# A change to a kernel

A Trainium2 kernel in Tile. Each change is traced through the code before it is run; then its result is given, and at the end why.

## The inputs

From the reference program:

~~~python
D_MODEL = 2048
BATCH = 1
SEQ = 512
DEPTH = 1
PLE_DIM = 256
MIX_WIDTH = D_MODEL
LRU_WIDTH = MIX_WIDTH // 2
LRU_BLOCKS = 16
LRU_BLOCK_DIM = LRU_WIDTH // LRU_BLOCKS
CONV_WIDTH = 4
LRU_C = 8.0
HEAD_DIM = 64
N_HEADS = (MIX_WIDTH - LRU_WIDTH) // HEAD_DIM
N_KV = 4
HEADS_PER_KV = N_HEADS // N_KV
KV_W = N_KV * HEAD_DIM
CMP_LEN = 32
CMP_STRIDE = 16
CMP_HIDDEN = 256
SEL_BLOCK = 64
N_SELECT = 16
N_LOCAL_FORCED = 2
WINDOW = 512
Q_BLOCK = 128
SEL_Q_CHUNK = 32
N_BUCKETS = 32
MAX_DISTANCE = 128
D_FF = 4 * D_MODEL
NORM_EPS = 1e-6
NEG_INF = -1e30
FORCE_SCORE = 1e4
IN_SIZES = (LRU_WIDTH, LRU_WIDTH, N_HEADS * HEAD_DIM, KV_W, KV_W, KV_W, KV_W, KV_W, KV_W, 3 * N_HEADS)
IN_DIM = sum(IN_SIZES)
SPLIT_POINTS = tuple(int(v) for v in np.cumsum(IN_SIZES)[:-1])
kernel_name = "hymba_rglru_nsa_hybrid_layer"
~~~

The reference program's inputs, by name, type and shape:

~~~text
x: float32 [1, 512, 2048]
p: float32 [1, 1, 512, 256]
norm_mix_pre: float32 [1, 2048]
norm_mix_post: float32 [1, 2048]
norm_mlp_pre: float32 [1, 2048]
norm_mlp_post: float32 [1, 2048]
w_in: float32 [1, 2048, 4656]
conv_w: float32 [1, 4, 1024]
conv_b: float32 [1, 1024]
lru_wa: float32 [1, 16, 64, 64]
lru_ba: float32 [1, 16, 64]
lru_wx: float32 [1, 16, 64, 64]
lru_bx: float32 [1, 16, 64]
lru_lambda: float32 [1, 1024]
cmp_pe_k: float32 [1, 32, 64]
cmp_w1_k: float32 [1, 2048, 256]
cmp_w2_k: float32 [1, 256, 64]
cmp_pe_v: float32 [1, 32, 64]
cmp_w1_v: float32 [1, 2048, 256]
cmp_w2_v: float32 [1, 256, 64]
rel_bias: float32 [32, 16]
gnorm_lru: float32 [1, 1024]
gnorm_nsa: float32 [1, 1024]
w_out: float32 [1, 2048, 2048]
mlp_w1: float32 [1, 2048, 8192]
mlp_w2: float32 [1, 8192, 2048]
ple_gate: float32 [1, 2048, 2048]
ple_proj: float32 [1, 256, 2048]
~~~

## The kernel

This version passes the check below. Parts that the changes do not touch are left out, as marked.

~~~python
import math
from contextlib import ExitStack
import numpy as np
import concourse.bass as bass
import concourse.tile as tile
from concourse import mybir
F32 = mybir.dt.float32
F32R = mybir.dt.float32r
AF = mybir.ActivationFunctionType
ALU = mybir.AluOpType
AX = mybir.AxisListType
P = 128
S = 512
D = 2048
KT = D // P
DFF = 8192
LW = 1024
NH = 16
NG = 4
R = 4
HD = 64
NB = 4
NCMP = 31
NBUCK = 32
NEG = -1e30
EPS = 1e-6
FC = 16
NCHUNK = DFF // P // FC
FW = 10
F0, F1, F2 = -11.75, -48, -3
NTAB = 1039
H = S // 2
PRIO = 20000
SL = 0.7
# ... lines 35 to 41 stand in the diff
PA = (-12, -11, -10, -9, -8, -6)
S4 = 4.5
SX = 8.0
WSA = (-3.5, -2.25, -0.75)
GA = (-11, -10, -7, -5, -5, -4, -4, -0.25, 0.75, 1.75, 2.75, 3.75, 4.75, 6, 6.5, 5.75, 7.75, 8.75, 9.25)
GV = (8.75, 9.75, 10.75)
GQ = (-6, -6, -6, -1.5)
QL = 1.0
HA = (-5, 6.5, 7, 12, 17.5, 18.5)
# ... lines 51 to 59 left out
GS = ()
SG = -2
SH = 0.25
GD = 5
GP = (7,)
GH = 6
GL = 11
GO = (-9, -8, -7, -6, -4.5, -3)
GG = (11, 13)
GX = (9, 11.5, 20, 22, 24, 26, 28)
# ... lines 70 to 80 stand in the diff
SB = 32
PP0 = 12
FW1 = 8
GTT = 3
X0 = 6
X1 = 2.5
XS = 0.45
N0 = -7.5
N1 = 0.75
# ... lines 90 to 102 left out
HL = 5
AHEAD = HL - 1
ORDER = (1, 2, 6, 7, 5, 4, 3)
# ... lines 106 to 108 left out
V_MIXPRE, V_MIXPOST, V_MLPPRE, V_MLPPOST = 0, 16, 32, 48
# ... lines 110 to 119 left out
class Strip:
    def __init__(self, src, mm, lo=None):
        self.src, self.mm, self.lo = src, mm, lo
class Build:
    def __init__(self, tc, ctx, A, out):
        self.tc, self.nc, self.ctx, self.A, self.out = tc, tc.nc, ctx, A, out
        self.T, self.hooks, self.strips, self.wait, self.hl, self.cur = {}, {}, [], [], {}, []
        self.now = None
    def pool(self, name, bufs=1, side=None, space=None, ctx=None):
        kw = {"reuse_waits": "tile"}
        if side is not None:
            kw["side"] = side
        if space is not None:
# ... lines 133 to 135 left out
        return (ctx or self.ctx).enter_context(self.tc.tile_pool(name=name, bufs=bufs, **kw))
    def split(self, hi, lo, src, gain=None, eng=None):
        nc = self.nc
        if gain is None:
            nc.scalar.activation(hi, src, AF.Copy)
            (eng or nc.vector).tensor_tensor(lo, src, f32(hi), op=ALU.subtract)
        else:
            nc.scalar.activation(hi, src, AF.Copy, scale=gain)
            nc.vector.scalar_tensor_tensor(lo, src, gain, f32(hi), op0=ALU.mult, op1=ALU.subtract)
    def mm3(self, ps, whi, wlo, ahi, alo, start, stop):
        mm = self.nc.tensor.matmul
        mm(ps, whi, ahi, start=start, stop=False)
        mm(ps, whi, alo, start=False, stop=False)
        mm(ps, wlo, ahi, start=False, stop=stop)
    def at(self, j, fn, *a):
        key = math.floor(4 * j + 0.5)
        assert self.now is None or key > self.now, (key, self.now)
        self.hooks.setdefault(key, []).append((fn, a))
    def fire(self, key):
        self.now = key
        for fn, a in self.hooks.pop(key, []):
            fn(*a)
# ... lines 158 to 161 left out
    def go(self):
        n = len(self.strips)
        j = min(self.hooks) // 4
        while j < n or self.wait or self.hooks:
            self.T["j"] = j
            self.fire(4 * j)
            if 0 <= j + AHEAD < n:
                s = self.strips[j + AHEAD]
                hi = self.wp.tile([P, 512], F32R, tag="shi", name="shi", bufs=HL)
                lo = self.wp.tile([P, 512], F32R, tag="slo", name="slo", bufs=HL)
                self.split(hi, lo, s.src(), eng=s.lo)
                self.hl[j + AHEAD] = (hi, lo)
# ... lines 174 to 177 left out
            for k in range(4):
                if k:
                    self.fire(4 * j + k)
                if 0 <= j < n:
                    self.strips[j].mm(j, k)
            self.hl.pop(j, None)
            j += 1
    def raw_tile(self):
        return self.wp.tile([P, 1024], F32, tag="raw", name="raw", bufs=5)
    def sum_tile(self, name="wsum"):
        return self.wp.tile([P, 1024], F32, tag="wsum", name=name, bufs=3)
    def bank(self, tag="mm"):
# ... lines 190 to 192 left out
        return self.ps.tile([P, S], F32, tag=f"b{b}", name="ps_" + tag, bufs=1)
# ... lines 194 to 196 left out
    def unit(self, shape=(P, 2, 2, H)):
        n = self.T["un"]
        self.T["un"] = n + 1
        return self.unit_y(shape) if n % 24 < 10 else self.unit_x(shape)
    def unit_x(self, shape=(P, 2, 2, H)):
        return self.T["cx"].tile(list(shape), F32R, tag="cx", name="cx", bufs=14)
    def unit_y(self, shape=(P, 2, 2, H)):
        return self.T["cy"].tile(list(shape), F32R, tag="cy", name="cy", bufs=10)
    def z_tile(self, name="z"):
        return self.T["zp"].tile([P, 2, S], F32, tag="z", name=name, bufs=self.T["zb"])
    def add_plain(self, base, src, acts, evict, cond, offs=(-7, -6, -5, -4)):
        q, st = {}, {}
        n = len(src)
        def load(i, c):
            q[i, c] = self.z_tile("zw").rearrange("p a n -> p (a n)") if n == 2 and c and cond == "Rm" else self.raw_tile()
            self.nc.sync.dma_start(q[i, c], src[i][:, c * 1024:(c + 1) * 1024])
        def mms(j, i, s, k):
            if i not in st:
                st[i] = self.bank()
            hi, lo = self.hl[j]
            u = acts[4 * s + k]
            self.mm3(st[i], hi[:, k * P:(k + 1) * P], lo[:, k * P:(k + 1) * P], u[:, 0], u[:, 1],
                     s + k == 0, s == 3 and k == 3)
        def mm(i, s):
            def f(j, k):
                if s == 0:
                    if i == 0:
                        for x in range(n):
                            mms(j + x, x, 0, k)
                else:
                    mms(j, i, s, k)
                if s == 3 and k == 3:
                    self.wait.append((cond, evict, i, st[i], st))
            return f
        for c, oo in enumerate((offs, (-3, 1, 2, 3) if n == 4 else (-5, -4))):
            for i in range(n):
                self.at(base + oo[i], load, i, c)
        for s in range(4):
            for i in range(n):
                self.strips.append(Strip(lambda i=i, s=s: q[i, s // 2][:, (s % 2) * 512:(s % 2 + 1) * 512], mm(i, s)))
    def add_col(self, src, units, evict, lead=FW, extra=()):
        q, st, extra = {}, [], list(extra)
        b, n, step = len(self.strips), src.shape[-1] // 512, 2 if extra else 1
        def load(h):
            q[h] = self.raw_tile()
            self.nc.sync.dma_start(q[h], src[:, h * 1024:(h + 1) * 1024])
        def mm(s):
            def f(j, k):
                if s + k == 0:
                    st.append(self.bank())
                hi, lo = self.hl[j]
                u = units[4 * s + k]
                self.mm3(st[0], hi[:, k * P:(k + 1) * P], lo[:, k * P:(k + 1) * P], u[:, 0], u[:, 1],
                         s + k == 0, s == n - 1 and k == 3)
                if s == n - 1 and k == 3:
                    self.wait.append(("zp", evict, st[0]))
            return f
        for h in range(n // 2):
            self.at(b + 2 * h * step - lead, load, h)
        for s in range(n):
            self.strips.append(Strip(lambda s=s: q[s // 2][:, (s % 2) * 512:(s % 2 + 1) * 512], mm(s)))
            if extra:
                self.strips.append(extra.pop(0))
    def load_a(self, q, src, m, nm):
        r, c = int(nm[0]) - 1, int(nm[1]) - 1
        q[nm] = self.raw_tile()
        self.nc.sync.dma_start(q[nm], src[m + r][:, c * 1024:(c + 1) * 1024])
    def sums(self, q, n, which):
# ... lines 265 to 271 left out
        elif which == 2:
# ... lines 273 to 275 left out
        elif which == 3:
# ... lines 277 to 279 left out
    def add_pair(self, n, q, units, sink, last=False, lo=lambda p: None, extra=()):
        st = {}
        extra = list(extra)
        nk = n // 512
        def mm(p, s):
            def f(j, k):
                if s == 0 and k == 0:
                    if not self.cur:
                        self.cur = [self.bank().rearrange("p (a n) -> p a n", a=2)]
                    self.cur.append(("sn", sink, p, self.cur[0][:, len(self.cur) - 1, :], st))
                hi, lo = self.hl[j]
                u = units[p][2 * s + k // 2]
                self.mm3(self.cur[-1][3], hi[:, k * P:(k + 1) * P], lo[:, k * P:(k + 1) * P], u[:, k % 2, 0, :],
                         u[:, k % 2, 1, :], s + k == 0, s == nk - 1 and k == 3)
                if s == nk - 1 and k == 3 and (len(self.cur) == 3 or last and p == ORDER[-1]):
                    self.wait += self.cur[1:]
                    self.cur = []
            return f
        for p in ORDER:
            for s in range(nk):
                self.strips.append(Strip(lambda p=p, s=s: q[NAME[p]][:, s * 512:(s + 1) * 512], mm(p, s), lo(p)))
                if s == nk - 1 and extra:
                    x = extra.pop(0)
                    if x:
                        self.strips.append(x)
        self.strips.extend(extra)
    def pair_a(self, b, src, m, units, sink, last=False, first=False, offs=None, lo=lambda p: None, extra=()):
        q = {}
        for nm, o in zip(("11", "12", "21", "22"), offs or PA):
            self.at(b + (o // 2 if first else o), self.load_a, q, src, m, nm)
        for o, which in zip(WSA, (1, 2, 3)):
            self.at(b + o, self.sums, q, 1024, which)
        self.at(b + (SX if extra else S4), self.sums, q, 1024, 4)
        self.add_pair(1024, q, units, sink, last, lo, extra)
    def open_z(self, zb):
        T = self.T
# ... lines 316 to 321 left out
    def snap(self, st, nm):
        st[nm] = self.T["sn"].tile([P, H], F32, tag="sn" + nm, name="sn" + nm, bufs=1)
        return st[nm]
    def z_evict(self, p, ps, st, z=None):
        v = self.nc.vector
        if p == 1:
            st["z"] = z if z is not None else self.z_tile()
        z1, z2 = st["z"][:, 0, :], st["z"][:, 1, :]
        if p == 1:
            self.nc.scalar.activation(self.snap(st, "p1"), ps, AF.Copy)
        elif p == 2:
            v.tensor_tensor(z1[:, :H], ps, st["p1"], op=ALU.add)
        elif p == 6:
            v.tensor_tensor(self.snap(st, "u2"), ps, st["p1"], op=ALU.add)
        elif p == 7:
            v.tensor_tensor(self.snap(st, "u3"), ps, st["u2"], op=ALU.add)
        elif p == 5:
            v.tensor_tensor(self.snap(st, "u4"), ps, st["u2"], op=ALU.add)
            v.tensor_tensor(z2[:, H:], ps, st["u3"], op=ALU.add)
        elif p == 4:
            v.tensor_tensor(z2[:, :H], ps, st["u3"], op=ALU.add)
        else:
            v.tensor_tensor(z1[:, H:], ps, st["u4"], op=ALU.add)
        return st["z"] if p == ORDER[-1] else None
    def square_sum(self, m, y, sq):
        self.nc.scalar.activation(sq, y, AF.Square)
        if m == 0:
            self.nc.gpsimd.tensor_tensor(self.msum, sq[:, 0], sq[:, 1], op=ALU.add)
        else:
            for i in range(2):
                self.nc.gpsimd.tensor_tensor(self.msum, self.msum, sq[:, i], op=ALU.add)
    def done(self, p):
        return {2: ((0, slice(0, H)),), 3: ((0, slice(H, S)),), 5: ((1, slice(H, S)),), 4: ((1, slice(0, H)),)}.get(p, ())
    def add_square(self, p, out, a, b, sq, rows):
        for r, c in self.done(p):
            self.nc.vector.tensor_tensor(out[:, r, c], a[:, r, c], b[:, r, c], op=ALU.add)
            self.nc.scalar.activation(sq[:, r, c], out[:, r, c], AF.Square)
        if p == ORDER[-1]:
            rows.extend(sq[:, i] for i in range(2))
    def store(self, dst, src, delay=1):
        self.at(self.now / 4 + delay, lambda: self.nc.scalar.dma_start(dst, src))
    def combo_sum(self, i, Y, t2):
        nc = self.nc
        y11, y12, y21, y22 = Y[0][:, :, :H], Y[0][:, :, H:], Y[1][:, :, :H], Y[1][:, :, H:]
        if i == 1:
            nc.gpsimd.tensor_tensor(y11, y12, y11, op=ALU.subtract)
        elif i == 2:
            nc.vector.tensor_tensor(t2, y22, y11, op=ALU.subtract)
        elif i == 3:
# ... lines 371 to 373 left out
    def combo_split(self, p, Y, t2, u, eng=None):
        y11, y12, y21, y22 = Y[0][:, :, :H], Y[0][:, :, H:], Y[1][:, :, :H], Y[1][:, :, H:]
        src = {1: y11, 2: y21, 6: t2, 7: y12, 5: y11, 3: y22, 4: y21}[p]
        self.split(u[:, :, 0, :], u[:, :, 1, :], src, eng=eng)
    def y_scale(self, e, a, b, i, rb):
        t = self.y[4 * a + i][:, :, b * H:(b + 1) * H]
        e.tensor_tensor(t, t, rb[:, b * H:(b + 1) * H].unsqueeze(1).to_broadcast([P, 2, H]), op=ALU.mult)
    def prep_g(self, p):
        for i in range(4):
            if p in (1, 2):
                self.y_scale(self.nc.gpsimd, p - 1, 1, i, self.T["R"])
            else:
                self.combo_sum(1 if p == 6 else 3, (self.y[i], self.y[4 + i]), None)
    def prep_a(self, ua, p, inside=False, scale=True, lo=None):
        v, g = self.nc.vector, self.nc.gpsimd
        rb = self.T["R"]
# ... lines 390 to 393 left out
        if p == ORDER[-1] and inside:
# ... lines 395 to 408 left out
        for i in range(4):
            if i < 3:
                ready(i + 1)
            self.combo_split(p, Y[i], t2.get(i), ua[p][i], lo)
    def rms_a(self, accs, n, name):
        nc = self.nc
        ps = self.bank("t")
        for t in range(NB):
            for i, a in enumerate(accs):
# ... lines 418 to 425 left out
        nc.vector.tensor_tensor(e, e, v, op=ALU.mult)
        nc.vector.tensor_scalar(e, e, -0.5, 1.5, op0=ALU.mult, op1=ALU.add)
        nc.vector.tensor_tensor(r, e, r0, op=ALU.mult)
        self.T["r" + name] = r
    def rms_b(self, name):
        nc = self.nc
        r = self.T["r" + name]
        ps2 = self.bank("t")
# ... lines 434 to 439 stand in the diff
    def sqrt_table(self):
        self.nc.scalar.activation(self.scrap, self.ones, AF.Sqrt)
    def run(self):
        tc, nc, A = self.tc, self.nc, self.A
        cp = self.cp = self.pool("const")
        self.wp = self.pool("w")
        self.vec = cp.tile([P, V_N], F32, name="vec")
        self.ident = cp.tile([P, P], F32, name="ident")
        self.ones = cp.tile([P, 1], F32, name="ones")
        nc.vector.memset(self.ones, 1.0)
        self.scrap = cp.tile([P, 1], F32, name="scrap")
# ... lines 451 to 458 stand in the diff
        with tc.high_priority(offset=PRIO), tc.manual_schedule():
            self.front()
            self.mid()
            self.back()
            self.go()
            assert not self.cur
            for nm in ("fbctx", "zctx", "snctx", "yctx", "cyctx", "cxctx"):
                self.T[nm].close()
    def open_cy(self, un=0):
        T = self.T
# ... lines 469 to 473 left out
    def open_y(self):
        T = self.T
        T["yctx"] = ExitStack()
        T["y"] = self.pool("y", side=RIGHT, ctx=T["yctx"])
        self.y = [self.y_tile(m) for m in range(KT // 2)]
    def y_tile(self, m, dt=F32):
        return self.T["y"].tile([P, 2, S], dt, tag=f"y{m}", name=f"y{m}", bufs=1)
    def y_row(self, k):
        return self.y[k // 2][:, k % 2]
    def front(self):
        nc, A, T, at = self.nc, self.A, self.T, self.at
        v, g, act, pe = nc.vector, nc.gpsimd, nc.scalar, nc.tensor
        V = self.vec
# ... lines 487 to 491 left out
        up = [self.unit((P, 2, S)) for _ in range(KT)]
        gw = T["x2"].tile([P, KT, P], F32R, name="gw")
# ... lines 494 to 496 left out
        xs = self.y_row
        def load_x(k):
            nc.sync.dma_start(xs(k), A["xT"][:, k, :])
# ... lines 500 to 506 left out
        def split_gate():
            src = T["graw"][:, :768].rearrange("p (k n) -> p k n", n=48)
            act.activation(gw[:, :, 0:48], src, AF.Copy)
            v.tensor_tensor(gw[:, :, 64:112], src, f32(gw[:, :, 0:48]), op=ALU.subtract)
        def x_step(k):
            gain = V[:, V_MIXPRE + k:V_MIXPRE + k + 1]
            self.split(up[k][:, 0], up[k][:, 1], xs(k), gain=gain)
        def x_square(k):
            sq = self.msum if k == 0 else T["x2"].tile([P, S], F32, tag="sq", name="sq", bufs=3)
            act.activation(sq, xs(k), AF.Square)
            if k == KT - 1:
                sq_last.append(sq)
            elif k:
                g.tensor_tensor(self.msum, self.msum, sq, op=ALU.add)
        def v_mm(j, q):
# ... lines 522 to 524 left out
            hi, lo = self.hl[j]
            u = up[j]
            t = slice(q * P, (q + 1) * P)
            pe.matmul(vps[q], u[:, 0, t], hi, start=j == 0, stop=False)
            pe.matmul(vps[q], u[:, 0, t], lo, start=False, stop=False)
            pe.matmul(vps[q], u[:, 1, t], hi, start=False, stop=j == KT - 1)
            if q == 3:
                for x in range(2):
                    pe.matmul(gps[0], gw[:, j, :], u[:, x], start=j + x == 0, stop=j + x == KT)
                if j == KT - 1:
# ... lines 535 to 537 left out
        def v_evict(t):
            o = self.T["zp"].tile([P, 8, P], F32R, tag="z", name="vvo", bufs=self.T["zb"])
            src = vps[t].rearrange("p (b d) -> p b d", d=HD)
            rc = T["ra"][:, t:t + 1]
            act.activation(o[:, :, :HD], src, AF.Copy, scale=rc)
            v.scalar_tensor_tensor(o[:, :, HD:], src, rc, f32(o[:, :, :HD]), op0=ALU.mult, op1=ALU.subtract)
            self.store(self.vv_d[t], f32(o))
        def gate_evict():
            T["gt"] = self.sum_tile("gt")
            v.tensor_tensor(rev(T["gt"][:, :S]), gps[0], T["R"], op=ALU.mult)
            at(T["j"] + GTT, gate_t)
        def gate_t():
# ... lines 550 to 555 left out
            act.activation(self.gate, self.gate, AF.Sigmoid)
# ... lines 557 to 561 left out
        for i in range(8):
# ... lines 563 to 565 left out
            for k in (2 * i + 1, 2 * i + 2):
                if k < KT:
# ... lines 568 to 571 left out
        for k in range(KT):
            at(-3.75 + XS * (k - 1) if k else -5, x_step, k)
            at(XQ + XS * (k - 1), x_square, k)
            self.strips.append(Strip(lambda k=k: wv[k - k % 2][:, (k % 2) * 512:(k % 2 + 1) * 512], v_mm))
        at(4, self.softplus)
        at(X0 - 0.25, self.sqrt_table)
        at(X0, lambda: self.rms_a([self.msum] + sq_last, D, "a"))
        at(X0 + X1, self.rms_b, "a")
        def post_prep():
# ... lines 581 to 587 left out
            self.gatec = keep.tile([P, NB, NH], F32, name="gatec")
# ... lines 589 to 604 left out
        def proj(nm, r, st):
            def f(ps):
                if r == 0:
                    st.append(self.z_tile())
                v.tensor_tensor(st[0][:, r], ps, T["Ra"], op=ALU.mult)
                if r and nm in mt:
                    self.store(self.z_d[zr[nm]:zr[nm] + 2].rearrange("a p n -> p a n"), st[0])
                elif r:
                    T["lz", nm] = st[0]
            return f
        for nm in order:
            b = pos[nm] = len(self.strips)
            m = mt[nm] if nm in mt else 8 + 2 * nm
            extra = self.compress(int(nm[1]), b) if nm in ("k0", "k1") else []
            st = []
            for r in range(2):
                self.add_col(A["w_in"][m + r], up, proj(nm, r, st), extra=extra[4 * r:4 * r + 4])
# ... lines 622 to 630 left out
        at(end + 0.5, self.sqrt_table)
        at(end + 0.75, lambda: self.rms_a([self.msum], LW, "l"))
        at(end + 2, self.rms_b, "l")
    def bias_load(self, o):
        nc, A = self.nc, self.A
        n = min(S, NTAB - S * o)
        t = self.T["oh", o] = self.T["bp"].tile([P, 528], F32, tag="oh", name="oh", bufs=3)
        nc.vector.memset(t[NBUCK:NBUCK + 1, 512:512 + NH], NEG)
        nc.sync.dma_start(t[:NBUCK, 512:512 + NH], A["rel_bias"])
        nc.sync.dma_start(t[:NBUCK + 1, :n], A["onehot"][:, S * o:S * o + n])
    def bias_table(self, o):
        nc = self.nc
        n = min(S, NTAB - S * o)
        t = self.T["oh", o]
        ps = self.bank("s")
        nc.tensor.matmul(ps[:NH, :n], t[:NBUCK + 1, 512:512 + NH], t[:NBUCK + 1, :n], start=True, stop=True)
        nc.scalar.activation(t[:NH, :n], ps[:NH, :n], AF.Copy, scale=-1.0)
        self.store(self.bv_d[:, S * o:S * o + n], t[:NH, :n])
    def bias_ap(self, h, off, step, rows):
        t = self.bv_d
        return bass.AP(tensor=t.tensor, offset=t.offset + h * NTAB + off, ap=[[step, rows], [1, S]])
# ... lines 652 to 674 left out
    def lru_tile(self, i, j):
        nc, A, V = self.nc, self.A, self.vec
        v, g, act = nc.vector, nc.gpsimd, nc.scalar
        t = {}
        def tl(nm, shape=(P, S)):
            t[nm] = self.lp.tile(list(shape), F32, tag=nm, name="l_" + nm, bufs=1)
            return t[nm]
        def tr(nm, shape=(P, S)):
            return tl(nm, shape).bitcast(F32R)
        def col(o):
            return V[:, o + i:o + i + 1]
        def g1():
            raw = tl("raw", (P, 2, P))
            for x, nm in enumerate(("lru_wa", "lru_wx")):
# ... lines 689 to 743 left out
        for o, fn in zip(LT, (g1, v2, a3, g2, v4, p5, a6, a7, b7, g7, v8, a9, v10, a12, g13)):
            self.at(j + o, fn)
    def open_compress(self):
        nc, A, T = self.nc, self.A, self.T
# ... lines 748 to 757 left out
    def compress(self, kv, b):
        nc, A, at = self.nc, self.A, self.at
        v, act, pe = nc.vector, nc.scalar, nc.tensor
        N = NG * NCMP
        q, bb, T = {}, {}, {}
        def load(i):
# ... lines 764 to 770 left out
        def block(i):
            bh, bl = (self.kp.tile([P, 4, NG, NCMP], F32R, tag=x, name=x, bufs=2) for x in ("bh", "bl"))
            bb[i] = bh, bl
            for x in range(4):
                j = 4 * i + x
                src = T["ck"][:, :, 2 * j:2 * j + 16 * (NCMP - 1) + 1:16]
# ... lines 777 to 779 left out
        def mm(s):
            def f(j, k):
                if k % 2:
                    return
                if s + k == 0:
                    T["ph"] = self.bank("s")
                hi, lo = self.hl[j]
                bh, bl = bb[s // 2]
                x = (2 * s + k // 2) % 4
                lh, ll = bh[:, x].rearrange("p g n -> p (g n)"), bl[:, x].rearrange("p g n -> p (g n)")
                sl = slice(k * P, k * P + 256)
                o = T["ph"][:N, :256]
                pe.matmul(o, lh, hi[:, sl], start=s + k == 0, stop=False)
                pe.matmul(o, lh, lo[:, sl], start=False, stop=False)
                pe.matmul(o, ll, hi[:, sl], start=False, stop=s == 7 and k == 2)
# ... lines 795 to 835 left out
        for o, fn in zip((17, 19, 21), (gelu, turn, second)):
# ... lines 837 to 839 left out
        nc, A, T, at = self.nc, self.A, self.T, self.at
# ... lines 841 to 844 left out
            def f(ps):
                if m % 2 == 0:
                    T["y1z"] = self.z_tile()
                v.tensor_tensor(T["y1z"][:, m % 2], ps, T["Rl"], op=ALU.mult)
                if m % 2:
                    self.store(self.y1_d[m - 1:m + 1].rearrange("a p n -> p a n"), T["y1z"])
# ... lines 851 to 895 left out
            def f(ps):
                y, l = self.y_row(m), yl[m - m % 2][:, m % 2]
                v.tensor_tensor(y, ps, T["Rn"], op=ALU.mult)
                v.tensor_tensor(y, y, l, op=ALU.add)
                act.activation(self.msum if m == 0 else l, y, AF.Square)
                if m >= KT - 2:
                    sq_last.append(l)
                elif m:
                    v.tensor_tensor(self.msum, self.msum, l, op=ALU.add)
# ... lines 905 to 921 left out
        for s, _, fn in sorted(todo, key=lambda x: x[:2]):
            self.at(j0 + rate * s, fn)
        self.at(j0 + rate * max(x[0] for x in todo) + BK, lambda: self.use_banks(mm=(0, 1, 2, 3, 4, 5), t=(6, 7)))
    def group(self, g, B, add):
        nc, T = self.nc, self.T
# ... lines 927 to 933 left out
        def load():
# ... lines 935 to 951 left out
        def q_hi(h):
            Q[h] = al("q", dt=F32R, bufs=4)
# ... lines 954 to 957 left out
        def k_hi():
            t["kh"], t["kl"] = (al(nm, (P, 2, S), F32R, bufs=2) for nm in ("kh", "kl"))
# ... lines 960 to 962 left out
        def kc_hi():
            for r in range(R):
                act.activation(self.kcd[:, 0, r, cols[r]], self.kcT[:, g, :], AF.Copy)
        def kc_lo():
            for r in range(R):
                v.tensor_tensor(self.kcd[:, 1, r, cols[r]], self.kcT[:, g, :], f32(self.kcd[:, 0, r, cols[r]]),
                                op=ALU.subtract)
        def vc_hi():
            for r in range(R):
                act.activation(self.vcb[rows[r], r, :HD], self.vct[rows[r], g, :], AF.Copy)
        def vc_lo():
            for r in range(R):
                v.tensor_tensor(self.vcb[rows[r], r, HD:], self.vct[rows[r], g, :], f32(self.vcb[rows[r], r, :HD]),
                                op=ALU.subtract)
        def c_score():
            psc = t["psc"] = self.bank("t")
            for r in range(R):
                mm(psc, self.kcd[:, 0, r, :], Q[r], start=r == 0, stop=False)
                mm(psc, self.kcd[:, 1, r, :], Q[r], start=False, stop=r == R - 1)
# ... lines 982 to 987 left out
        def c_min():
# ... lines 989 to 992 left out
            v.tensor_tensor(t["pc"], v3, cs[:, 0, :].unsqueeze(2).to_broadcast([P, 16, 32]), op=ALU.subtract)
        def c_exp():
            act.activation(t["pc"], t["pc"], AF.Exp, scale=-1.0)
        def c_sum():
# ... lines 997 to 999 left out
            c1 = cs.rearrange("p (t r) -> p t r", r=R)
            v.tensor_tensor(c1, c1, self.gatec[:, :, 4 * g:4 * g + 4], op=ALU.mult)
        def c_norm():
            po.tensor_tensor(t["pc"], t["pc"], t["cs"][:, 1, :].unsqueeze(2).to_broadcast([P, 16, 32]), op=ALU.mult)
# ... lines 1004 to 1013 left out
        for o, fn in zip(GA, (load, load_cmp, q_turn, k_hi, kc_hi, k_lo, kc_lo, c_score, c_bias, c_turn, c_min, c_exp, c_sum,
                              vc_hi, vc_lo, c_norm, c_back, c_hi, c_lo)):
            add(B + o, fn)
        for n in range(3):
            add(B + GV[n], lambda n=n: load_v(n))
        for r in range(R):
# ... lines 1020 to 1023 left out
    def al_tile(self, tag, shape=(P, S), dt=F32, bufs=1):
        return self.al.tile(list(shape), dt, tag=tag, name="al_" + tag, bufs=bufs)
    def ar_tile(self, tag, shape=(P, S), dt=F32, bufs=1):
        return self.ar.tile(list(shape), dt, tag=tag, name="ar_" + tag, bufs=bufs)
    def head(self, g, r, B, add, t, Q):
        nc, T = self.nc, self.T
# ... lines 1030 to 1033 left out
        PP, X, st = {}, {}, {}
        def load_tb():
            X["tb"] = al("tb", bufs=2)
            nc.sync.dma_start(X["tb"], self.bias_ap(h, 0, 1, P))
        def score(qt):
            if qt == 0:
                st["mn"], st["sm"] = (ar("st" + x, (P, NB, 2), bufs=3) for x in "ms")
# ... lines 1041 to 1055 left out
        def bias(qt):
            n = S - qt * P
            for b in range(2):
                PP[qt, b] = al(f"P{qt}", (P, n), bufs=4)
# ... lines 1060 to 1083 left out
        def hi(x):
            b, kt = TURNS[x]
            pt = X["pt", x]
            if kt == 1:
                X["p3", b] = al("p3", (P, P), bufs=2)
                act.activation(X["p3", b], pt[:, 3 * P:], AF.Copy)
            n = S - (kt % 2) * P
            X["hl", x] = al("ph", dt=F32R, bufs=3)[:, :n], al("pl", dt=F32R, bufs=3)[:, :n]
            act.activation(X["hl", x][0], pt[:, :n], AF.Copy)
        def lo(x):
            a, b = X["hl", x]
            v.tensor_tensor(b, X["pt", x][:, :S - (TURNS[x][1] % 2) * P], f32(a), op=ALU.subtract)
        def pv(x):
            b, kt = TURNS[x]
            po, vv = X["po"], t["vv", kt]
            for y in X["hl", x]:
                if kt == 2:
                    for c in range(2):
                        mm(po[:, :2 * P], vv[:, 0, c, :], y[:, 2 * P * c:2 * P * c + 2 * P], start=False,
                           stop=c == 1 and y is X["hl", x][1])
# ... lines 1104 to 1112 left out
        mine, other = slice(64 * e, 64 * e + 64), slice(64 * (1 - e), 64 * (1 - e) + 64)
# ... lines 1114 to 1123 left out
        def square():
            X["sq"] = self.msum if i == 0 else self.sum_tile("sq")[:, :S] if i == 7 else ar("om")
            act.activation(X["sq"], T["ot"], AF.Square)
        def square_sum():
# ... lines 1128 to 1132 left out
            if i == 7:
                T["osq"].append(X["sq"])
            elif i:
                pool.tensor_tensor(self.msum, self.msum, X["sq"], op=ALU.add)
        for o, fn in zip(HA, (load_tb, total, norm, pv_c, out_a, out_b)):
            add(B + o, fn)
        for qt in range(NB):
            for o, fn in zip((HSC, HBI, HEX), (score, bias, exp)):
                add(B + o[qt], lambda fn=fn, qt=qt: fn(qt))
        for x in range(5):
            for o, fn in zip((HTU, HHI, HLO, HPV), (turn, hi, lo, pv)):
                add(B + o[x], lambda fn=fn, x=x: fn(x))
# ... lines 1145 to 1152 left out
    def add_ple(self, strips, cond):
        nc = self.nc
        q = {}
        b = len(self.strips)
        def load(i):
            q[i] = self.raw_tile()[:, :512]
            nc.sync.dma_start(q[i], self.A["ple_proj"][i])
        def mm(i):
            ps = []
            def f(j, k):
                if k % 2 == 0:
                    ps.append(self.bank())
                hi, lo = self.hl[j]
                u = self.T["pu"]
                for x in range(2) if k % 2 == 0 else ():
                    sl = slice((k + x) * P, (k + x + 1) * P)
                    self.mm3(ps[-1], hi[:, sl], lo[:, sl], u[x][:, 0], u[x][:, 1], x == 0, x == 1)
                if k == 3:
                    self.wait.append((cond, out, i, ps))
            return f
        def out(i, ps):
            t = self.sum_tile("ppo")
            for x in range(2):
                nc.scalar.activation(t[:, x * S:(x + 1) * S], ps[x], AF.Copy)
# ... lines 1177 to 1183 stand in the diff
        v, g, act = nc.vector, nc.gpsimd, nc.scalar
        V = self.vec
        b0 = len(self.strips)
        at(b0 - 7, self.ple_units)
        self.add_ple(range(PLE1), "j")
        up, sq_last = [], []
        def open_back():
            self.flush()
            T["ylctx"].close()
            self.open_z(2)
            up.extend(self.unit((P, 2, S)) for _ in range(KT))
        def ro():
            self.rms_a([self.msum] + T["ysq"], D, "o")
        xs = self.y_row
        def x_tile():
            return T["x2"].tile([P, 2, S], F32, tag="xt", name="xt", bufs=2)
        def load_x(k):
            t = x_tile() if k % 8 < 4 else self.z_tile("xz")
            nc.sync.dma_start(t, A["xT"][:, k:k + 2, :])
            T["xt", k], T["xt", k + 1] = t[:, 0], t[:, 1]
        def h1_a(k):
            (g if k % 2 else v).tensor_tensor(xs(k), xs(k), T["Ro"], op=ALU.mult)
        def h1_b(k):
            y = xs(k)
            v.scalar_tensor_tensor(y, y, V[:, V_MIXPOST + k:V_MIXPOST + k + 1], T["xt", k], op0=ALU.mult, op1=ALU.add)
            act.activation(up[k][:, 0], y, AF.Copy, scale=V[:, V_MLPPRE + k:V_MLPPRE + k + 1])
            self.store(self.h1_d[k], y)
        def h1_c(k):
            y = xs(k)
            v.scalar_tensor_tensor(up[k][:, 1], y, V[:, V_MLPPRE + k:V_MLPPRE + k + 1], f32(up[k][:, 0]),
                                   op0=ALU.mult, op1=ALU.subtract)
            act.activation(self.msum if k == 0 else T["xt", k], y, AF.Square)
        def h1_d(k):
            xt = T["xt", k]
            if k == KT - 1:
                sq_last.append(xt)
            elif k:
                g.tensor_tensor(self.msum, self.msum, xt, op=ALU.add)
        def h1_e(k):
            act.activation(xs(k), xs(k), AF.Copy, scale=V[:, V_MLPPRE + k:V_MLPPRE + k + 1])
        def h1_at(k):
            return b0 + max(HO, SL * (k - 3) + HO)
        def plain_a(m0):
            def f(i, ps, st):
                if i % 2 == 0:
                    st["z"] = x_tile()
                t = st["z"][:, i % 2]
                v.tensor_tensor(t, ps, T["Rm"], op=ALU.mult)
                v.scalar_tensor_tensor(t, t, 0.0, t, op0=ALU.max, op1=ALU.mult)
                if i % 2:
                    self.store(self.f_d[m0 + i - 1:m0 + i + 1].rearrange("a p n -> p a n"), st["z"])
            return f
        def sink_a(m):
            def f(p, ps, st):
                z = self.z_evict(p, ps, st)
                if z is not None:
                    zf = z.rearrange("p a n -> p (a n)")
                    v.scalar_tensor_tensor(zf, zf, 0.0, zf, op0=ALU.max, op1=ALU.mult)
                    self.store(self.f_d[m:m + 2].rearrange("a p n -> p a n"), z)
            return f
        def open_fb():
            T["x2ctx"].close()
            T["fbctx"] = ExitStack()
            T["fb"] = self.pool("fb", side=RIGHT, ctx=T["fbctx"])
        bk = len(self.strips)
        at(b0, open_back)
        at(b0 + 0.25, self.sqrt_table)
# ... lines 1251 to 1254 left out
        self.add_plain(bk, [A["mlp_w1"][m] for m in range(4)], up, plain_a(0), "Rm", (-8.5, -7.5, -6.5, -5.5))
        if NPL > 4:
            self.add_plain(bk + 16, [A["mlp_w1"][m] for m in range(4, NPL)], up, plain_a(4), "Rm", (-7, -6))
        for k in range(KT):
# ... lines 1259 to 1261 left out
            for i, fn in enumerate((h1_a, h1_b, h1_c, h1_d)):
                at(h1_at(k) + i, fn, k)
        at(bk + RMT, self.sqrt_table)
        at(bk + RMT, lambda: self.rms_a([self.msum] + sq_last, D, "m"))
        at(bk + RMT + 1.25, self.rms_b, "m")
        ua = {}
        b = len(self.strips)
        for m in range(NPL, DFF // P, 2):
            self.pair_a(b, A["mlp_w1"], m, ua, sink_a(m), first=m == NPL and NPL == 4, offs=WO if m == NPL and NPL > 4 else None, last=m == DFF // P - 2)
            b += 14
        for p, j in zip(ORDER, PMG):
            at(bk + j, self.prep_g, p)
        for p, j in zip(ORDER, PMX):
            at(bk + j, self.prep_a, ua, p, True)
        at(bk + 28.5, open_fb)
        base = len(self.strips)
# ... lines 1278 to 1286 left out
        def open_out():
            self.flush()
            self.y = [self.y_tile(m) for m in range(KT // 2)]
        def out_b(c, m, ps):
            y = self.y_row(m)
            if c == 0:
                act.activation(y, ps, AF.Copy)
            else:
                v.tensor_tensor(y, ps, y, op=ALU.add)
# ... lines 1296 to 1305 stand in the diff
            def load(h):
                q[h] = self.raw_tile()
                nc.sync.dma_start(q[h], A["mlp_w2"][c, m][:, h * 1024:(h + 1) * 1024])
            def mm(s):
                def f(j, k):
                    if s + k == 0:
                        st.append(self.bank())
                    hi, lo = self.hl[j]
                    u = ub[c][4 * s + k]
                    self.mm3(st[0], hi[:, k * P:(k + 1) * P], lo[:, k * P:(k + 1) * P], u[:, 0], u[:, 1],
                             s + k == 0, s == 3 and k == 3)
                    if s == 3 and k == 3:
                        self.wait.append(("j", out_b, c, m, st[0]))
                return f
            for h in range(2):
                at(b + 2 * h - FW, load, h)
            for s in range(4):
                self.strips.append(Strip(lambda s=s: q[s // 2][:, (s % 2) * 512:(s % 2 + 1) * 512], mm(s)))
        at(base, open_out)
        at(base, sq_last.clear)
        for c in range(NCHUNK):
            cb = len(self.strips)
            for k in range(FC):
                o = F0 + 0.5 * k if c == 0 else F1 + 4 * k if k < 8 else F2 + 0.4 * (k - 8)
                if k % 2 == 0:
                    at(cb + o - (4 if c == 0 or k < 14 else 0.5), load_f, c, k)
                at(cb + o, prep_b, c, k)
            for m in range(KT):
                add_full(c, m)
        last = len(self.strips)
        ug = []
        T["h"] = {}
# ... lines 1338 to 1435 stand in the diff
    n = np.maximum(n, 0)
    nf = np.maximum(n, 1).astype(np.float32)
    large = 16 + (np.log(nf / np.float32(16)) / np.float32(math.log(8.0)) * np.float32(16)).astype(np.int32)
    return np.where(n < 16, n, np.minimum(large, 31))
def _onehot():
    dist = S - 1 - np.arange(NTAB)
    b = np.where(dist >= 0, _bucket(dist), NBUCK)
    return (np.arange(NBUCK + 1)[:, None] == b[None, :]).astype(np.float32)
def _tiles(w):
    k, n = w.shape
# ... lines 1446 to 1448 left out
def layout(i):
    A = {}
    A["xT"] = i["x"][0].T.reshape(KT, P, S).transpose(1, 0, 2)
# ... lines 1452 to 1472 left out
    A["w_gate"] = w[:, base + 6 * kv:].reshape(KT, P, 48).transpose(1, 0, 2).reshape(P, KT * 48)
# ... lines 1474 to 1477 left out
        A[n] = b.reshape(P, 1024)
    A["cmp_pe"] = np.stack([i[n][0].reshape(16, P).T for n in ("cmp_pe_k", "cmp_pe_v")], axis=1)
    for n in ("cmp_w1_k", "cmp_w1_v"):
        A[n] = i[n][0].reshape(16, P, 256).transpose(1, 0, 2).reshape(P, 16 * 256)
# ... lines 1482 to 1488 left out
    A["ple_gate"] = _tiles(i["ple_gate"][0])
# ... lines 1490 to 1494 left out
def build(nc, A):
    out = nc.dram_tensor("out_dram", (P, KT, S), F32, kind="ExternalOutput").ap()
    args = {n: nc.dram_tensor(f"in_{n}_dram", a.shape, mybir.dt.from_np(a.dtype), kind="ExternalInput").ap()
# ... lines 1498 to 1504 left out
    A = {n: np.ascontiguousarray(a) for n, a in layout({k: np.asarray(v) for k, v in inputs.items()}).items()}
# ... lines 1506 to 1510 left out
~~~

## The check

Each version is built for the chip and then run in the instruction-level simulator with its race detector on. The run must end, and the outputs must be finite and agree with the reference within bounds. A version can fail by a data race, a semaphore race, a deadlock, NaN or inf, wrong values, a read of memory that it has not written, or a refusal by the build. The simulator fills memory that was never written with NaN and refuses most reads of bytes that still belong to an earlier tile. Tile gives a tile its slot at its first write; tiles of one tag take their slots in the order in which the code first writes them, while other ready work may be reordered; a deadlock over slots is found when the kernel is built.

## Change 1, to the kernel above

~~~diff
--- before.py
+++ after.py
@@ -35,7 +35,6 @@
 RMT = 11.5
 WO = (-12, -11, -10, -9, -7, -5)
 NPL = 6
-NPG = 6
 G6 = (-7, -6)
 G4 = 21
 LT = (0, 1, 2, 2.75, 3, 4.5, 5, 5.5, 6, 6, 6.75, 8, 8.5, 9.5, 10.5)
@@ -70,11 +69,12 @@
 RO0 = 1.75
 RO1 = 0.5
 HO = 2.75
-RF0 = 1.75
-RF1 = 0.5
+RF0 = 0.75
+RF1 = 0.75
+GT8 = (1.75, 2.75, 4, 4.25, 4.75, 8.5, 10.5, 12.25)
 SF = 0.7
 PMG = (13.5, 15, 18, 20)
-PLE1 = 5
+PLE1 = 4
 BK = -0.5
 XQ = -3.75
 GT = -3.75
@@ -434,6 +434,9 @@
         for t in range(NB):
             nc.tensor.matmul(ps2[:, t * P:(t + 1) * P], r[:, t:t + 1].to_broadcast([P, P]), self.ident,
                              start=True, stop=True)
+        if name in self.direct:
+            self.T["R"] = self.T["R" + name] = ps2
+            return
         rb = self.rl if name == "l" else self.cp.tile([P, S], F32, tag="rb", name="rb" + name, bufs=1)
         nc.scalar.activation(rb, ps2, AF.Copy)
         self.T["R"] = self.T["R" + name] = rb
@@ -451,8 +454,9 @@
         self.msum = cp.tile([P, S], F32, name="msum")
         self.ps = self.pool("ps", space=bass.MemoryType.PSUM)
         self.rings = {}
+        self.direct = ("f",)
         dp = self.pool("dram", space=bass.MemoryType.DRAM)
-        for nm, shape in (("bv_d", [NH, NTAB]), ("z_d", [16, P, S]), ("y1_d", [KT, P, S]), ("h1_d", [KT, P, S]), ("h2_d", [KT, P, S]),
+        for nm, shape in (("bv_d", [NH, NTAB]), ("z_d", [16, P, S]), ("y1_d", [KT, P, S]), ("h1_d", [KT, P, S]),
                           ("f_d", [DFF // P, P, S]), ("pp_d", [KT, P, S])):
             setattr(self, nm, dp.tile(shape, F32, name=nm))
         self.vv_d = dp.tile([NB, P, 8, P], F32, name="vv_d")
@@ -1177,7 +1181,7 @@
             nc.sync.dma_start(self.pp_d[2 * i:2 * i + 2].rearrange("a p n -> p a n"),
                               t.rearrange("p (a n) -> p a n", a=2))
         for x, i in enumerate(strips):
-            self.at(b - 8 + x, load, i)
+            self.at(b - 8 + x if x < 3 else b - 4.75, load, i)
             self.strips.append(Strip(lambda i=i: q[i], mm(i)))
     def back(self):
         nc, A, T, at = self.nc, self.A, self.T, self.at
@@ -1296,10 +1300,10 @@
             if c == NCHUNK - 1:
                 sq = self.msum if m == 0 else self.sum_tile("fsq")[:, :S]
                 act.activation(sq, y, AF.Square)
-                if m >= KT - 2:
+                if m == KT - 1:
                     sq_last.append(sq)
                 elif m:
-                    g.tensor_tensor(self.msum, self.msum, sq, op=ALU.add)
+                    v.tensor_tensor(self.msum, self.msum, sq, op=ALU.add)
         def add_full(c, m):
             q, st = {}, []
             b = len(self.strips)
@@ -1338,98 +1342,71 @@
         at(last - 8, self.ple_units)
         self.add_ple(range(PLE1, 8), "j")
         bg = len(self.strips)
-        def load_h(k, n):
-            if n == 4:
-                t = fb_tile("hy").rearrange("p a b n -> p (a b) n")
+        def fb_tile(name):
+            return T["fb"].tile([P, 2, 2, S], F32, tag="fy", name=name, bufs=1)
+        def load_h(i, n):
+            if n == 2:
+                w = fb_tile("hy")
+                t = [w[:, 0], w[:, 1]]
+                nc.sync.dma_start(w.rearrange("p a b n -> p (a b) n"), self.h1_d[2 * i:2 * i + 4].rearrange("a p n -> p a n"))
             else:
-                t = self.z_tile("hz")
-            nc.sync.dma_start(t, self.h1_d[k:k + n].rearrange("a p n -> p a n"))
-            for i in range(n):
-                T["h"][k + i] = t[:, i, :]
-        def h2_a(k):
+                t = [self.z_tile("hz")]
+                nc.sync.dma_start(t[0], self.h1_d[2 * i:2 * i + 2].rearrange("a p n -> p a n"))
+            for a in range(n):
+                T["h"][i + a] = t[a]
+        def h2_k(k):
             y = xs(k)
-            (g if k % 2 else v).tensor_tensor(y, y, T["Rf"], op=ALU.mult)
-        def h2_b(k):
-            y = xs(k)
-            v.scalar_tensor_tensor(y, y, V[:, V_MLPPOST + k:V_MLPPOST + k + 1], T["h"][k], op0=ALU.mult, op1=ALU.add)
+            v.scalar_tensor_tensor(y, y, V[:, V_MLPPOST + k:V_MLPPOST + k + 1], T["h"][k // 2][:, k % 2], op0=ALU.mult, op1=ALU.add)
             ug.append(self.unit((P, 2, S)))
             act.activation(ug[k][:, 0], y, AF.Copy)
-        def h2_c(k):
+        def h2_a(i):
+            y, r = self.y[i], T["Rf"]
+            if i == 0:
+                for a in range(2):
+                    v.tensor_tensor(y[:, a], y[:, a], r, op=ALU.mult)
+                    h2_k(a)
+            else:
+                v.tensor_tensor(y, y, r.unsqueeze(1).to_broadcast([P, 2, S]), op=ALU.mult)
+                h2_k(2 * i)
+                h2_k(2 * i + 1)
+        def h2_lo(k):
             v.tensor_tensor(ug[k][:, 1], xs(k), f32(ug[k][:, 0]), op=ALU.subtract)
-            if k % 2:
-                self.store(self.h2_d[k - 1:k + 1].rearrange("a p n -> p a n"), self.y[k // 2])
-        def fb_tile(name):
-            return T["fb"].tile([P, 2, 2, S], F32, tag="fy", name=name, bufs=1)
-        def load_ph(m):
-            if m == 2:
-                t = T["ph", m] = self.z_tile("pz"), self.z_tile("pz")
-            else:
-                t = fb_tile("pz")
-                t = T["ph", m] = t[:, 0], t[:, 1]
-            for x, src in zip(t, (self.pp_d, self.h2_d)):
-                nc.sync.dma_start(x, src[m:m + 2].rearrange("a p n -> p a n"))
-        def plain_g(i, ps, st, m0=0):
-            i += m0
-            pp, h = T["ph", i - i % 2]
-            o = pp[:, i % 2]
+        def load_pp(i):
+            t = T["pp", i] = self.z_tile("pz")
+            nc.sync.dma_start(t, self.pp_d[2 * i:2 * i + 2].rearrange("a p n -> p a n"))
+        def gate_out(m, ps):
+            o, y = T["pp", m // 2][:, m % 2], xs(m)
             t = T["fb"].tile([P, S], F32, tag="t2", name="og", bufs=1)
-            act.activation(t, ps, AF.Sigmoid)
-            g.tensor_tensor(o, o, t, op=ALU.mult)
-            g.tensor_tensor(o, o, h[:, i % 2], op=ALU.add)
-            if i % 2:
-                self.store(self.out[:, i - 1:i + 1, :], pp, GD)
-        def g_sink(m):
-            def f(p, ps, st):
-                z = self.z_evict(p, ps, st)
-                if m < KT - 2:
-                    parts = [(r, slice(0, S)) for r in range(2)] if z is not None else []
-                else:
-                    parts = self.done({2: 0, 7: 2}.get(p, p))
-                if not parts:
-                    return
-                (pp, h), zz = T["ph", m], st["z"]
-                for r, c in parts:
-                    o = zz[:, r, c]
-                    act.activation(o, o, AF.Sigmoid)
-                    v.tensor_tensor(o, o, pp[:, r, c], op=ALU.mult)
-                    v.tensor_tensor(o, o, h[:, r, c], op=ALU.add)
-                if m < KT - 2:
-                    self.store(self.out[:, m:m + 2, :], z, 2)
-                elif p == 4:
-                    nc.sync.dma_start(self.out[:, m + 1, :], zz[:, 1])
-                elif p in (2, 3, 7):
-                    nc.sync.dma_start(self.out[:, m, c], o)
-            return f
-        at(last - 14, load_h, 0, 4)
+            for c in (slice(0, S),) if m < KT - 1 else (slice(0, H), slice(H, S)):
+                act.activation(t[:, c], ps[:, c], AF.Sigmoid)
+                v.tensor_tensor(o[:, c], o[:, c], t[:, c], op=ALU.mult)
+                v.tensor_tensor(o[:, c], o[:, c], y[:, c], op=ALU.add)
+                if m == KT - 1:
+                    nc.sync.dma_start(self.out[:, m, c], o[:, c])
+            if m == KT - 2:
+                nc.sync.dma_start(self.out[:, m, :], o)
+            elif m % 2 and m < KT - 1:
+                self.store(self.out[:, m - 1:m + 1, :], T["pp", m // 2])
+        at(last - 14, load_h, 0, 2)
+        at(last - 11, load_h, 2, 1)
+        at(last - 9, load_h, 3, 1)
         at(last, self.flush)
-        at(last, self.sqrt_table)
+        at(last + 0.25, self.sqrt_table)
         at(last + RF0, lambda: self.rms_a([self.msum] + sq_last, D, "f"))
         at(last + RF0 + RF1, self.rms_b, "f")
-        for k in range(4, 8, 2):
-            at(last, load_h, k, 2)
-        for k in range(KT):
-            for i, fn in enumerate((h2_a, h2_b, h2_c)):
-                at(max(last + RF0 + RF1 + 0.25, bg + SF * (k - 3) + SG) + i * SH, fn, k)
-        at(bg + 0.25, load_h, 8, 4)
-        at(bg + 3, load_h, 12, 2)
-        at(bg + 5, load_h, 14, 2)
-        self.add_plain(bg, [A["ple_gate"][m] for m in range(4)], ug, plain_g, "Rf", (-12, -11, -10, -7))
-        if NPG > 4:
-            self.add_plain(bg + 16, [A["ple_gate"][m] for m in range(4, NPG)], ug,
-                           lambda i, ps, st: plain_g(i, ps, st, 4), "Rf", G6)
-            at(bg + G4, load_ph, 4)
-        ue = {}
-        at(bg + GL, load_ph, 0)
-        at(bg + GL + 1, load_ph, 2)
-        for m in range(NPG, KT, 2):
-            b = len(self.strips)
-            self.pair_a(b, A["ple_gate"], m, ue, g_sink(m), last=m == KT - 2, offs=GO if m == NPG else None,
-                        lo=lambda p, m=m: g if p in GP and m == NPG else None)
-            at(b + GH, load_ph, m)
-        for p, j in zip(ORDER, GX):
-            at(bg + j, self.prep_a, ue, p, True, False, g if p in GS else None)
-        for p, j in zip(ORDER[2:4], GG):
-            at(bg + j, self.prep_g, p)
+        for i in range(KT // 2):
+            j = last + GT8[i]
+            for o, fn, k in zip((0, 0.5, 0.75), (h2_a, h2_lo, h2_lo), (i, 2 * i, 2 * i + 1)):
+                at(j + o, fn, k)
+        at(last + GT8[1] + 1.5, load_h, 4, 2)
+        at(last + GT8[2] + 1.5, load_h, 6, 1)
+        at(last + GT8[3] + 1.5, load_h, 7, 1)
+        self.add_plain(bg, [A["ple_gate"][m] for m in range(4)], ug, lambda i, ps, st: gate_out(i, ps), "Rf",
+                       (-8.5, -7.75, -6.75, -5.75))
+        for m in range(4, KT):
+            self.add_col(A["ple_gate"][m], ug, lambda ps, m=m: gate_out(m, ps), 8)
+        for i in range(KT // 2):
+            at(bg + (10, 11, 16.5)[i] if i < 3 else bg + 8 * i - 4, load_pp, i)
 def T_close(T, nm):
     return lambda: T[nm].close()
 def _bucket(n):
~~~

### Trace

**Step 1, the hunks in order.**
- Constants: `NPG` goes, RF0/RF1 become 0.75/0.75, `GT8` appears, `PLE1` goes 5 to 4. This moves strips between the two `add_ple` calls.
- `rms_b`: for a name in `self.direct`, the PSUM bank `ps2` itself becomes `T["R"]` and `T["Rf"]`, with no copy to `rb`.
- `run`: `self.direct = ("f",)`; the DRAM tile `h2_d` goes.
- `add_ple`: loads with x >= 3 move to `b - 4.75` (tag `raw`, 5 slots).
- `out_b`: only m = 15 enters `sq_last`; `msum` adds move from GpSimd to VectorE.
- Tail: the paired gate (`pair_a`, `g_sink`, `prep_a`) is replaced by a plain gate: `add_plain` for m 0..3 and `add_col` for m 4..15. `load_h`, `h2_a`, `h2_lo`, `load_pp` and `gate_out` touch tags `z`, `fy`, `t2`, the units, and `y`.

**Step 2, `Rf` in PSUM.** Does any illegal engine read it? `h2_a` is its only printed consumer, all on `v`: `v.tensor_tensor(y, y, r.unsqueeze(1)...)`. It has one PSUM input, which the Trainium skill's PSUM page allows VectorE; the GpSimd branch `(g if k % 2 else v)` is deleted. The four matmuls fill disjoint 128-column ranges. A later `start=True` clears bits and not data, so all four blocks remain. The last printed ring setting is `mm=(0, 1, 2, 3, 4, 5), t=(6, 7)`; `rms_a` and `rms_b` take one t bank each and no later printed code takes another. Any later ring change is left out. Within those lines the bank is not retaken.

**Step 3, sums of squares.** Is m = 14 lost? `elif m:` now adds it, and m = 15 enters `sq_last`. `at(last, self.flush)` stands before `rms_a` at last+0.75. All sixteen are counted.

**Step 4, raw ring in the tail.** A strip is split at j = strip - 4, which ends its read. With times relative to `last`, loads run: m15 -14, -12; pT (`ple_units`) -8; ple4..7 -8, -7, -6, -4.75; gate (bg = last+4) -4.5, -3.75, -2.75, -1.75; second halves +1, +5, +6, +7; then m=4 at +12, +14. With five slots, one is free for each load once every tile five or more places earlier has been read. For ple7 at -4.75 these reach to m15's second half, read by -5. Gate 0 at -4.5 needs pT's tile, read at -5. Gate 1 at -3.75 needs ple4, read at -4. The +1 load needs ple7, read at -1; +5 needs gate 0, read at +4; +12 needs gate 3, read at +7. Every printed load comes after its release.

**Step 5, tail units.** Are `ug` halves written before the gate's matmuls are traced? First strip, j = last+4, reads ug[0..3]: i=0 at 1.75 with lo at 2.25 and 2.5; i=1 at 2.75 with lo at 3.25 and 3.5. s=1 at last+8 reads ug[4..7]: the lo of i=3 is at 4.75 and 5. s=2 at last+12 reads ug[8..11]: i=5 at 8.5, lo by 9.25. s=3 at last+16 reads ug[12..15]: i=7 at 12.25, lo by 13. All are in time.

**Step 6, `gate_out` operands.** m=0 is queued at strip bg+12, and `load_pp` 0 is at bg+10. m=4 ends at bg+19 with `load_pp` 2 at bg+16.5. m=14 ends at bg+59 with `load_pp` 7 at bg+52. Under cond "Rf" and "zp" both keys exist by then, as far as printed lines show. Names are bound before use.

**Step 7, the other effect of `PLE1`.** The same constant sits in `back`: `self.add_ple(range(PLE1), "j")`, with `b0` taken before it and `bk = len(self.strips)` after it. So `bk` was b0+5 and is now b0+4. Do the producers of `up` move with `bk`? `h1_at(k)` returns `b0 + max(HO, SL * (k - 3) + HO)`, tied to b0, with HO = 2.75 unchanged. Each k runs `at(h1_at(k) + i, fn, k)` for i = 0..3.

For k = 0..3 the maximum is HO:
- `h1_a` b0+2.75
- `h1_b` b0+3.75, writes `up[k][:, 0]`
- `h1_c` b0+4.75, writes `up[k][:, 1]`

**Step 8, the reader.** `self.add_plain(bk, [A["mlp_w1"][m] for m in range(4)], up, ...)` puts its first strip at bk. That strip runs `mms(j + x, x, 0, k)` with `u = acts[4 * s + k]`, and `mm3` takes `u[:, 0]` and `u[:, 1]`. Before the change j = b0+5, after 4.75: safe by a quarter strip. Now j = b0+4.

`go` does `fire(4 * j)`, then for k = 0 calls `strips[j].mm(j, 0)`, and only at k = 3 calls `self.fire(4 * j + 3)`, which holds key 4(b0+4)+3 = b0+4.75.

- k=0: reads `up[0][:, 1]`, not yet written.
- k=1 (4.25): reads `up[1][:, 1]`, not yet written.
- k=2 (4.5): reads `up[2][:, 1]`, not yet written.
- k=3 (4.75): the hook fires first, so `up[3]` is sound.

**Step 9, can anything close it?** The hi halves at 3.75 are in time. `up.extend(self.unit(...))` in `open_back` only makes tiles and writes nothing. `h1_c` is the only printed writer of the lo halves. The lines left out before the loop cannot change `i` or `h1_at`. Dependency tracking can order a read only after writes already traced; for these matmuls the write comes later, as a write after a read. The matmul thus meets bytes of a unit slot that this tile has not written: an earlier tile's bytes, or never-written ones.

Later trips hold: s=1 at b0+8 needs up[7][:, 1], written at 2.75 + 2.8 + 2, about b0+7.5. s=2 at b0+12 needs up[11], about 10.25. s=3 at b0+16 needs up[15], about 13.25.

**Step 10, raw ring at the start of `back`.** The plain loads at b0-3.5, -2.5 and -1.5 follow the splits at -4, -3 and -2. The preceding users are left out, so the earliest entries cannot be fully settled.

**Step 11, weighing.** The redesigned tail traces cleanly. The fault lies at the first MLP strip: moving `bk` one strip earlier makes three low halves be read before `h1_c` writes them, on every schedule, since it is fixed by trace order. NaN or wrong values could only follow from that read. The forecast is a refused read of unwritten or stale bytes.

Verdict before the run: it reads memory that it has not written, or goes out of bounds (chance of passing: 7 in 100).

### Result

The version read memory that it had not written, or went out of bounds.

~~~text
RuntimeError: Attempt to read data for sbuf tensor cy_7373 (id: 1290) accessed memory that's potentially conflicting with
  - al_tb_6106 (line 1029, 
~~~

## Trying a fix

Steps 7 to 9 found this fault. The refused tile `cy_7373` is likely a unit of `up`: its slot still holds bytes of `al_tb_6106`, an attention tile from the `al_tile` line 1029. The message is cut after that line number. The repair must trace `h1_c` for k = 0 to 2 before strip `bk`.

~~~diff
--- before.py
+++ after.py
@@ -1264,6 +1264,6 @@
                 at(h1_at(k - 7) + 3.75, load_x, k)
             at(max(h1_at(k) + GE, b0 + GE0), h1_e, k)
-            for i, fn in enumerate((h1_a, h1_b, h1_c, h1_d)):
-                at(h1_at(k) + i, fn, k)
+            for o, fn in zip((0, 1, 1.25, 3), (h1_a, h1_b, h1_c, h1_d)):
+                at(h1_at(k) + o, fn, k)
         at(bk + RMT, self.sqrt_table)
         at(bk + RMT, lambda: self.rms_a([self.msum] + sq_last, D, "m"))
~~~

For k = 0 to 3, `h1_b` stays at b0+3.75 and `h1_c` lands at b0+4. `go` fires that key before `mm(j, 0)`, so every low half is traced before its reader. The load, `h1_a`, `h1_b` and `h1_d` hooks keep their keys, so the `xt` and `z` rings gain no later use. No tile is added. The remaining risk is a second fault in left-out lines or in the redesigned tail, which this stop may have hidden. Chance of passing: 77 in 100.

The patched version passed the check.

The run confirms that a low half traced by b0+4 lets the first strip pass, in the simulator and not on a chip. The patch cures the fault and keeps `PLE1 = 4`. It gives up spacing: for all sixteen k, `h1_c` follows `h1_b` by a quarter strip instead of a whole one. "before strip `bk`" is too strict: `fire` precedes each `mm`, so b0+4, 4.25 and 4.5 suffice for k = 0, 1, 2. Naming `up` and the attention tile rests partly on left-out lines.

## Why change 1 failed

Tile can order a read only after writes already traced. Here `go` fixes the trace order through `fire` and `mm`: it traced the matmul reads of three low halves before the writes of `h1_c`, and the refused read bears this out. A hook on the same key as a `mm` call is traced first, so equality is enough.

Before the change `PLE1 = 5` put the first `mlp_w1` strip at b0+5, a quarter strip after `h1_c`.

A chip would be harmed (not run): `mm(ps, whi, alo, ...)` adds products with leftover bytes, and the code has no wait for a write traced later.

The trace in hindsight. Steps 7 to 9 decided it and hold. The later trips have more room in the patched version: the last low halves of their groups are traced at about b0+6.75, 9.5 and 12.5, while those strips begin at b0+8, 12 and 16.

The first result bears out step 11's forecast of a refused read. Steps 2, 6 and 10 rested partly on left-out lines: the bank rings, the `wait` handling and the earlier raw tiles. The stop in `back` said nothing about how the tail of steps 3 to 6 runs in the simulator. The patched version leaves those lines and the raw loads as the change wrote them, and it passed, so no second fault showed there.

To carry over. When a constant changes how many strips stand before a consumer, list every producer anchored to the older base and recompute each write time against the new first read, down to the quarter strip.
